# A change to a kernel

A Trainium2 kernel in Tile for eight cores. Each change is traced through the code before it is run; then its result is given, and at the end why.

## The inputs

From the reference program:

~~~python
D_MODEL = 1024
BATCH = 1
SEQ = 256
DEPTH = 2
MEM_LEN = 256
HEAD_DIM = 64
EPS = 1e-6
A_WIDTH = D_MODEL // 2
A_HEADS = A_WIDTH // HEAD_DIM
MOBA_BLOCK = 256
MOBA_TOPK = 3
MOBA_QCHUNK = 64
B_HEADS = 4
B_VW = D_MODEL // 4
B_DV = B_VW // B_HEADS
B_DK = B_DV // 2
B_KW = B_HEADS * B_DK
GATE_RANK = 16
GATE_TEMP = 16.0
GLA_CHUNK = 64
M_WIDTH = D_MODEL // 4
M_HEADS = 4
M_DH = M_WIDTH // M_HEADS
IN_SPLITS = (A_WIDTH, A_WIDTH, A_WIDTH, A_WIDTH,
             B_KW, B_KW, B_VW, B_VW, GATE_RANK,
             M_WIDTH, M_WIDTH)
IN_PROJ = sum(IN_SPLITS)
kernel_name = "hymba_moba_gla_mem_hybrid"
_drawn_inputs = setup_float32
def setup_float32(seed: int = 0) -> dict:
    key = jax.random.key(0)
    ks = jax.random.split(key, 16)
    f32 = jnp.float32
    def gain(k, shape):
        return 1.0 + 0.02 * jax.random.normal(k, shape, f32)
    return {
        "x": jax.random.normal(ks[0], (BATCH, SEQ, D_MODEL), f32),
        "mem": jax.random.normal(ks[1], (BATCH, MEM_LEN, D_MODEL), f32),
        "g_pre": gain(ks[2], (DEPTH, D_MODEL)),
        "w_in": jax.random.normal(ks[3], (DEPTH, D_MODEL, IN_PROJ), f32) * D_MODEL ** -0.5,
        "g_q_moba": gain(ks[4], (DEPTH, HEAD_DIM)),
        "g_k_moba": gain(ks[5], (DEPTH, HEAD_DIM)),
        "w_gate_up": jax.random.normal(ks[6], (DEPTH, GATE_RANK, B_KW), f32) * GATE_RANK ** -0.5,
        "b_gate_up": 0.1 * jax.random.normal(ks[7], (DEPTH, B_KW), f32),
        "g_gla_out": gain(ks[8], (DEPTH, B_DV)),
        "g_mem": gain(ks[9], (DEPTH, D_MODEL)),
        "w_mem_kv": jax.random.normal(ks[10], (DEPTH, D_MODEL, 2 * M_WIDTH), f32) * D_MODEL ** -0.5,
        "g_q_mem": gain(ks[11], (DEPTH, M_DH)),
        "g_k_mem": gain(ks[12], (DEPTH, M_DH)),
        "w_out": jax.random.normal(ks[13], (DEPTH, D_MODEL, D_MODEL), f32) * (D_MODEL * 2 * DEPTH) ** -0.5,
    }
def setup_float32(seed=0):
    import zlib
    import numpy as np
    out = dict(_drawn_inputs(seed))
    spreads = {}
    factors = {'mem': 2.72,
     'g_pre': 5.843,
     'g_q_moba': 8.0,
     'g_k_moba': 8.0,
     'w_gate_up': 2.781,
     'b_gate_up': 6.282,
     'g_gla_out': 8.0,
     'g_mem': 8.0,
     'g_q_mem': 8.0,
     'g_k_mem': 8.0}
    for name, (base, spread) in spreads.items():
        noise = np.random.default_rng([zlib.crc32(name.encode()), seed]).standard_normal(out[name].shape)
        drawn = base * np.exp(spread * noise) if base else spread * noise
        out[name] = __import__('jax').numpy.asarray(drawn.astype(out[name].dtype))
    for name, factor in factors.items():
        out[name] = (out[name] * factor).astype(out[name].dtype)
    return out
def setup_inputs():
    return {k: jnp.asarray(v).astype(jnp.bfloat16) for k, v in setup_float32(0).items()}
~~~

## The kernel

This version passes the check below.

~~~python
import numpy as np
import ml_dtypes
import concourse.bass as bass
from concourse import mybir
BF = mybir.dt.bfloat16
F32 = mybir.dt.float32
FR = mybir.dt.float32r
AF = mybir.ActivationFunctionType
OP = mybir.AluOpType
AX = mybir.AxisListType
EPS = 1e-6
GROUPS = [list(range(8))]
def input_shard_spec():
    return {}
def _levels():
    t = np.arange(128)
    mats, masks = [], []
    for s in (64, 32, 16, 8, 4, 2, 1):
        ref = (t // (2 * s)) * 2 * s + s - 1
        lo, hi = np.minimum(ref, t), np.maximum(ref, t)
        mats.append((t[:, None] > lo[None, :]) & (t[:, None] <= hi[None, :]))
        same = (t[:, None] // (2 * s)) == (t[None, :] // (2 * s))
        masks.append(same & ((t % (2 * s)) < s)[:, None] & ((t % (2 * s)) >= s)[None, :])
    masks.append(np.eye(128, dtype=bool))
    mats.append(np.zeros((128, 128), bool))
    mats.append(t[:, None] <= t[None, :])
    mats.append(t[:, None] > t[None, :])
    mats = np.stack(mats, 1).astype(np.uint8)
    half = np.zeros((128, 4, 2, 64), np.uint8)
    for n, m in enumerate(masks):
        g, b = n % 4, n // 4
        if n == 0:
            half[:, g, b] = m[:, 64:128]
        else:
            half[0:64, g, b] = m[0:64, 0:64]
            half[64:128, g, b] = m[64:128, 64:128]
    return mats.reshape(128, 1280), half.reshape(128, 512)
def _consts():
    mats, masks = _levels()
    i = np.arange(256)
    bias = np.zeros((8, 128, 384), np.float32)
    for h in range(8):
        b = np.where(i[None, :] <= i[:, None], (2.0 ** -(h + 1)) * i[None, :], -1e30)
        bias[h, :, 0:128] = b[0:128, 0:128]
        bias[h, :, 128:384] = b[128:256, :]
    bf = lambda a: a.astype(ml_dtypes.bfloat16)
    return bf(np.eye(128)), np.concatenate([mats, masks], axis=1), bf(bias)
def kernel(tc, ins, outs):
    ET = mybir.EngineType
    with tc.manual_schedule(engines={ET.PE, ET.Activation, ET.DVE}):
        _kernel(tc, ins, outs)
def _kernel(tc, ins, outs):
    nc = tc.nc
    out = outs[0]
    ident_np, pack_np, bias_np = _consts()
    ident_d = nc.inline_tensor(ident_np, name="cident")
    pack_d = nc.inline_tensor(pack_np, name="cpack")
    bias_d = nc.inline_tensor(bias_np, name="cbias")
    with tc.sbuf_pool(name="sb", bufs=1) as pool, tc.psum_pool(name="pu", bufs=1) as pu, tc.psum_pool(name="pq", bufs=1) as pq, tc.psum_pool(name="pt", bufs=1) as pt, tc.psum_pool(name="pm", bufs=4) as pm:
        def T(name, shape, dt=F32):
            return pool.tile(shape, dt, name=name)
        def M(shape, dt=F32):
            return pm.tile(shape, dt, name="m")
        def PU():
            return pu.tile([128, 2, 512], F32, name="U")
        def PQ():
            return pq.tile([128, 256], F32, name="qk")
        def PT():
            return pt.tile([128, 512], F32, name="tok")
        hot = T("hot", [128, 512], BF)
        nc.vector.memset(hot[:], 0.0)
        def warm(n, ps=None):
            ps = M([128, 512]) if ps is None else ps
            for _ in range(n):
                nc.tensor.matmul(ps[:], lhsT=hot[:, 0:128], rhs=hot[:, 0 : ps.shape[1]], start=True, stop=True)
        hpe = nc.tensor.snap(nc.tensor.partition_id() % 2)
        warm(5)
        ident_bf = T("ident_bf", [128, 128], BF)
        identb = ident_bf[:]
        x_s = T("x_s", [128, 2, 1024], BF)
        vec = T("vec", [16, 128], BF)
        vecm = T("vecm", [16, 128], BF)
        nc.sync.dma_start(out=x_s[:, 0, :], in_=ins["x"][0, 0:128, :])
        nc.scalar.dma_start(out=ident_bf[:], in_=ident_d[:, :])
        nc.sync.dma_start(out=x_s[:, 1, :], in_=ins["x"][0, 128:256, :])
        nc.scalar.dma_start(out=vec[:], in_=ins["g_pre"].rearrange("l (k p) -> (l k) p", p=128))
        nc.scalar.preload_act_table_set("natural_log_exp_and_others")
        ps_ = nc.sync.partition_id()
        pv_ = nc.vector.partition_id()
        hv = nc.vector.snap(pv_ % 2)
        hgs = nc.sync.snap(ps_ // 2)
        hgp = nc.gpsimd.snap(nc.gpsimd.partition_id() // 2)
        wgu = T("wgu", [16, 2, 32], BF)
        bgu = T("bgu", [128, 2, 32], BF)
        ggla = T("ggla", [128, 2, 64], BF)
        vec2 = T("vec2", [8, 64], BF)
        nc.gpsimd.dma_start(out=wgu[:], in_=ins["w_gate_up"].rearrange("l r c -> r l c")[:, :, bass.ds(hgp * 32, 32)])
        nc.gpsimd.dma_start(out=bgu[:], in_=ins["b_gate_up"][:, bass.ds(hgp * 32, 32)].partition_broadcast(128))
        WC = 608
        ZC, VA, GA, VG, GG, GM, AQ, AK, BQ, BK, MQ = 0, 32, 96, 160, 224, 288, 352, 416, 480, 512, 544
        wb = [T(f"wb{l}", [128, 8, WC], BF) for l in range(2)]
        wr0 = T("wr0", [128, 8, WC], FR)
        mem_s = T("mem_s", [128, 2, 1024], BF)
        wm = [T(f"wm{l}", [128, 8, 128], BF) for l in range(2)]
        woA = [T(f"woA{l}", [128, 8, 128], BF) for l in range(2)]
        woG = [T(f"woG{l}", [128, 4, 128], BF) for l in range(2)]
        pack = T("pack", [128, 1792], mybir.dt.uint8)
        bias = T("bias", [128, 384], BF)
        x_o = T("x_o", [128, 2, 128], BF)
        def load_w(l, names):
            w = ins["w_in"][l].rearrange("(k p) c -> p k c", p=128)
            segs = {
                "rb": (ZC, None, 16), "bq": (BQ, 2048 + 32 * hgs, 32), "bk": (BK, 2176 + 32 * hgs, 32),
                "mq": (MQ, 2832 + 64 * hgs, 64), "aq": (AQ, 64 * ps_, 64), "ak": (AK, 512 + 64 * ps_, 64),
                "va": (VA, 1024 + 64 * ps_, 64), "vg": (VG, 2304 + 64 * hgs, 64),
                "ga": (GA, 1536 + 64 * ps_, 64), "gg": (GG, 2560 + 64 * hgs, 64), "gm": (GM, 3088 + 64 * hgs, 64),
            }
            for nm in names.split():
                dst, c, n = segs[nm]
                sl = slice(2816, 2832) if c is None else bass.ds(c, n)
                nc.sync.dma_start(out=wb[l][:, :, dst : dst + n], in_=w[:, :, sl])
        def load_m(l):
            wmd = ins["w_mem_kv"][l].rearrange("(k p) c -> p k c", p=128)
            nc.sync.dma_start(out=wm[l][:, :, 0:64], in_=wmd[:, :, bass.ds(hgs * 64, 64)])
            nc.sync.dma_start(out=wm[l][:, :, 64:128], in_=wmd[:, :, bass.ds(hgs * 64 + 256, 64)])
        def load_o(l):
            wod = ins["w_out"][l]
            cs = bass.ds(ps_ * 128, 128)
            a = wod[0:512, :].rearrange("(r p) c -> p r c", p=64)[:, :, cs]
            nc.sync.dma_start(out=woA[l][0:64, :, :], in_=a)
            nc.sync.dma_start(out=woG[l][0:64, :, :], in_=wod[512:768, :].rearrange("(h p) c -> p h c", p=64)[:, :, cs])
            nc.sync.dma_start(out=woG[l][64:128, :, :], in_=wod[768:1024, :].rearrange("(h p) c -> p h c", p=64)[:, :, cs])
        load_w(0, "rb")
        nc.sync.dma_start(out=pack[:], in_=pack_d[:, :])
        load_w(0, "bq bk mq aq ak")
        nc.sync.dma_start(out=mem_s[:], in_=ins["mem"][0].rearrange("(t p) c -> p t c", p=128))
        nc.sync.dma_start(out=vecm[:], in_=ins["g_mem"].rearrange("l (k p) -> (l k) p", p=128))
        for n, nm in enumerate(("g_q_moba", "g_k_moba", "g_q_mem", "g_k_mem")):
            nc.sync.dma_start(out=vec2[2 * n : 2 * n + 2, :], in_=ins[nm][:, :])
        load_m(0)
        nc.sync.dma_start(out=bias[:], in_=bias_d[bass.ds(ps_, 1), :, :].squeeze(0))
        load_w(0, "va ga vg gg gm")
        load_w(1, "rb")
        nc.sync.dma_start(out=ggla[:], in_=ins["g_gla_out"][:, :].partition_broadcast(128))
        nc.sync.dma_start(out=x_o[:], in_=ins["x"][0].rearrange("(t p) c -> p t c", p=128)[:, :, bass.ds(ps_ * 128, 128)])
        load_o(0)
        load_m(1)
        load_w(1, "aq ak bq bk mq vg gg gm")
        def dup_o(l):
            nc.gpsimd.tensor_copy(woA[l][64:128, :, :], woA[l][0:64, :, :])
        epst = T("epst", [128, 1])
        nc.vector.memset(epst[:], EPS)
        ones2 = T("ones2", [128, 2], FR)
        nc.vector.memset(ones2[:].bitcast(F32), 1.0)
        blk = T("blk", [128, 128], FR)
        nc.vector.memset(blk[:].bitcast(F32), 0.0)
        nc.vector.memset(blk[0:64, 0:64].bitcast(F32), 1.0 / 64)
        nc.vector.memset(blk[64:128, 64:128].bitcast(F32), 1.0 / 64)
        flag = T("flag", [128, 1])
        fl2 = T("fl2", [128, 2])
        nc.vector.memset(fl2[:, 0:1], 0.0)
        nc.vector.memset(fl2[:, 1:2], 1.0)
        nc.vector.tensor_copy(flag[:], fl2[:, bass.ds(hv, 1)])
        vOz = T("vOz", [128, 2, 64], FR)
        nc.vector.memset(vOz[:].bitcast(F32), 0.0)
        ident = T("ident", [128, 128])
        identr = T("identr", [128, 128], FR)
        sel = T("sel", [128, 2, 4, 32], FR)
        nc.vector.memset(sel[:].bitcast(F32), 0.0)
        nc.vector.tensor_copy(identr[:], identb)
        nc.gpsimd.tensor_copy(ident[:], identb)
        for a in range(2):
            p = slice(32 * a, 32 * a + 32)
            nc.vector.tensor_copy(sel[p, a], ident_bf[p, 32 * a : 32 * a + 32].unsqueeze(1).to_broadcast([32, 4, 32]))
        junk = T("junk", [128, 1024], BF)
        def sumsq_rows(src, ss, t):
            nc.scalar.activation(junk[:], src[:, t, :], AF.Square, accum_out=ss[:, t : t + 1])
        ss_x = T("ss_x", [128, 2])
        sumsq_rows(x_s, ss_x, 0)
        vT_ps = M([128, 16], BF)
        nc.tensor.transpose(vT_ps[:], vec[:], ident_bf[0:16, 0:16])
        vT = T("vT", [128, 16])
        nc.vector.tensor_copy(vT[:], vT_ps[:])
        gown = T("gown", [128, 1])
        nc.vector.tensor_copy(gown[:], vT[:, bass.ds(pv_ + 8, 1)])
        def transposes(src, k2):
            ps = M([128, 2, 256], BF)
            for kk in range(2):
                k = 2 * k2 + kk
                for t in range(2):
                    nc.tensor.transpose(ps[:, kk, t * 128 : t * 128 + 128], src[:, t, k * 128 : k * 128 + 128], identb)
            return ps
        def conv(eng, a, b):
            (eng.copy if eng is nc.scalar else eng.tensor_copy)(wr0[:, :, a:b], wb[0][:, :, a:b])
        hT0 = T("hT0", [128, 8, 256], FR)
        r_ps = pt.tile([16, 256], F32, name="tok")
        def rank_in(ks):
            for k in ks:
                nc.tensor.matmul(r_ps[:], lhsT=wr0[:, k, 0:16], rhs=hT0[:, k, :], start=(k == 0), stop=(k == 7))
        for k2 in range(4):
            ps = transposes(x_s, k2)
            k = 2 * k2
            nc.vector.tensor_scalar_mul(hT0[:, k, :], ps[:, 0, :], vT[:, k : k + 1])
            if k2 == 0:
                conv(nc.vector, 0, 16)
            if k2 < 3:
                nc.scalar.mul(hT0[:, k + 1, :], ps[:, 1, :], vT[:, k + 1 : k + 2])
            else:
                nc.vector.tensor_scalar_mul(hT0[:, k + 1, :], ps[:, 1, :], vT[:, k + 1 : k + 2])
        rank_in(range(8))
        sumsq_rows(x_s, ss_x, 1)
        wguf = T("wguf", [16, 32], FR)
        nc.vector.tensor_copy(wguf[:], wgu[:, 0, :])
        r0 = T("r0", [16, 256], FR)
        nc.vector.tensor_copy(r0[:], r_ps[:])
        def head_gains_mm():
            ps = pt.tile([128, 24], BF, name="tok")
            nc.tensor.transpose(ps[0:64, 0:8], vec2[:], ident_bf[0:8, 0:8])
            nc.tensor.transpose(ps[:, 8:24], vecm[:], ident_bf[0:16, 0:16])
            return ps[0:64, 0:8], ps[:, 8:24]
        def head_gains(v2_ps, vm_ps):
            vTm = T("vTm", [128, 16])
            nc.vector.tensor_copy(vTm[:], vm_ps)
            v2 = T("v2", [64, 8])
            nc.vector.tensor_copy(v2[:], v2_ps)
            gqk = T("gqk", [64, 4])
            for a in range(2):
                nc.vector.scalar_tensor_tensor(
                    out=gqk[:, 2 * a : 2 * a + 2], in0=v2[:, 4 * a : 4 * a + 2], scalar=0.125,
                    in1=v2[:, 4 * a + 2 : 4 * a + 4], op0=OP.mult, op1=OP.mult)
            return gqk, vTm
        def gate_weight_a(l, ps=None):
            ps = M([16, 8, 128], BF) if ps is None else ps
            for k in range(8):
                nc.tensor.transpose(ps[:, k, :], wb[l][:, k, 0:16], identb)
            return ps
        def gate_weight_c(l, ps):
            rbT = T(f"rbT{l}", [16, 8, 128], BF)
            for h in range(2):
                nc.vector.tensor_copy(rbT[:, 4 * h : 4 * h + 4, :], ps[:, 4 * h : 4 * h + 4, :])
            return rbT
        def gate_weight_b(l, rbT, ps):
            for k in range(8):
                nc.tensor.matmul(ps[:, k, :], lhsT=rbT[:, k, :], rhs=wgu[:, l, :], start=True, stop=True)
            nc.scalar.copy(wb[l][:, :, 0:32], ps[:])
        def row_scales(ss, name):
            lnv = T(name + "ln", [128, 2])
            rr = T(name, [128, 2, 4])
            nc.scalar.activation(lnv[:], ss[:], AF.Ln, bias=epst[:], scale=1.0 / 1024)
            nc.vector.tensor_scalar(out=rr[:, :, 2], in0=ss[:], scalar1=EPS / 1024, scalar2=EPS * EPS, op0=OP.mult, op1=OP.add)
            nc.scalar.activation(rr[:, :, 0], lnv[:], AF.Exp, scale=-0.5)
            nc.scalar.activation(rr[:, :, 1], lnv[:], AF.Exp, scale=-1.0)
            nc.vector.tensor_scalar_mul(rr[:, :, 3], rr[:, :, 2], 32.0)
            return rr
        memT = T("memT", [128, 8, 256], FR)
        ss_m = T("ss_m", [128, 2])
        mkT = [T(f"mkT{l}", [128, 256], FR) for l in range(2)]
        mv = [T(f"mv{l}", [128, 2, 64], FR) for l in range(2)]
        msq, mvT, mrk = [None] * 2, [None] * 2, [None] * 2
        wmr = [T(f"wmr{l}", [128, 8, 128], FR) for l in range(2)]
        def mem_weights(l, half, eng):
            eng.tensor_tensor(
                out=wmr[l][:, :, 64 * half : 64 * half + 64], in0=wm[l][:, :, 64 * half : 64 * half + 64],
                in1=vTm[:, 8 * l : 8 * l + 8].unsqueeze(2).to_broadcast([128, 8, 64]), op=OP.mult)
        def mem_mm(l, ps=None):
            ps = M([128, 256]) if ps is None else ps
            for k in range(8):
                nc.tensor.matmul(ps[:], lhsT=wmr[l][:, k, :], rhs=memT[:, k, :], start=(k == 0), stop=(k == 7))
            return ps
        def mem_norm_a(l, ps):
            msq[l] = T(f"msq{l}", [128, 256], FR)
            nc.scalar.activation(msq[l][:], ps[:], AF.Square)
        def mem_vT(l, ps):
            mvT[l] = T(f"mvT{l}", [64, 256])
            nc.scalar.copy(mvT[l][:], ps[64:128, :])
        def mem_norm_mm(l, ps=None):
            ps = M([128, 256]) if ps is None else ps
            for t in range(2):
                nc.tensor.matmul(ps[:, t * 128 : t * 128 + 128], lhsT=e2m[:, t, :], rhs=identr[:], start=(t == 0), stop=False)
            nc.tensor.matmul(ps[:], lhsT=blk[:], rhs=msq[l][:], start=False, stop=True)
            return ps
        def mem_norm_b(l, ps):
            mrk[l] = T(f"mrk{l}", [64, 256])
            nc.scalar.activation(mrk[l][:], ps[0:64, :], AF.Ln)
            nc.scalar.activation(mrk[l][:], mrk[l][:], AF.Exp, scale=-0.5)
        def mem_kT(l, ps):
            nc.vector.scalar_tensor_tensor(out=mkT[l][64:128, :], in0=ps[0:64, :], scalar=gqk[:, 2 + l : 3 + l], in1=mrk[l][:], op0=OP.mult, op1=OP.mult)
        def mem_v_mm(l):
            ps = M([128, 2, 64])
            for t in range(2):
                nc.tensor.transpose(ps[:, t, :], mvT[l][:, t * 128 : t * 128 + 128], ident[0:64, 0:64])
            return ps
        def mem_v(l, ps):
            nc.vector.tensor_tensor(out=mv[l][:], in0=ps[:], in1=rr_m[:, :, 0:1].to_broadcast([128, 2, 64]), op=OP.mult)
        def mm8(dst, lhs, rhs, start=True, stop=True, ks=range(8)):
            for k in ks:
                nc.tensor.matmul(dst, lhsT=lhs(k), rhs=rhs(k), start=start and k == 0, stop=stop and k == 7)
        def trn(dst, a, ks=range(8)):
            mm8(dst, lambda k: wr0[:, k, a : a + 128], lambda k: hT0[:, k, :], ks=ks)
        def tok(s, i, ks=range(8)):
            if s.l == 0:
                mm8(s.U[:, i, VA:AQ], lambda k: hT0[:, k, i * 128 : i * 128 + 128], lambda k: wr0[:, k, VA:AQ], ks=ks)
                return
            a, b = ((VA, GG), (VA, VG), (VG, AQ))[i]
            mm8(s.Us[i][:, 0 : b - a], lambda k: s.hk(i, k), lambda k: s.w[:, k, a:b], ks=ks)
        class Layer:
            pass
        def prep(l, ss):
            s = Layer()
            s.l = l
            s.n = lambda a: f"{a}_{l}"
            n = s.n
            s.rr = row_scales(ss, n("rr"))
            s.e2b = T(n("e2b"), [128, 2, 128], FR)
            if l:
                nc.gpsimd.tensor_copy(s.e2b[:], s.rr[:, :, 2:3].to_broadcast([128, 2, 128]))
            if l == 0:
                prep_own(s)
            return s
        def prep_own(s):
            n = s.n
            s.ro = T(n("ro"), [128, 4])
            nc.vector.tensor_copy(s.ro[:], s.rr[:, bass.ds(hv, 1), :].squeeze(1))
            s.f0 = T(n("f0"), [128, 1])
            nc.vector.tensor_tensor(out=s.f0[:], in0=s.rr[:, 0, 1:2], in1=flag[:], op=OP.mult)
        def gate_exp(s):
            l, n = s.l, s.n
            zt = T(n("zt"), [128, 2, 32])
            for t in range(2):
                nc.vector.scalar_tensor_tensor(out=zt[:, t, :], in0=s.z[:, t, 0:32], scalar=s.rr[:, t, 0:1], in1=bgu[:, l, :], op0=OP.mult, op1=OP.add)
            za = T(n("za"), [128, 2, 32])
            nc.vector.scalar_tensor_tensor(out=za[:], in0=zt[:], scalar=-1.0, in1=zt[:], op0=OP.mult, op1=OP.min)
            nc.scalar.activation(za[:], za[:], AF.Exp)
            nc.scalar.activation(za[:], za[:], AF.Ln, bias=1.0)
            s.zt, s.za = zt, za
        def gate_in(s):
            s.z = M([128, 2, 32])
            for t in range(2):
                nc.tensor.matmul(s.z[:, t, :], lhsT=r0[:, t * 128 : t * 128 + 128], rhs=wguf[:], start=True, stop=True)
        def gate_la(s):
            n = s.n
            s.la = T(n("la"), [128, 32], FR)
            nc.vector.scalar_tensor_tensor(out=s.la[:], in0=s.zt[:, bass.ds(hv, 1), :].squeeze(1), scalar=0.0,
                                           in1=s.za[:, bass.ds(hv, 1), :].squeeze(1), op0=OP.min, op1=OP.subtract)
            s.la0 = T(n("la0"), [128, 32], FR)
            nc.vector.scalar_tensor_tensor(out=s.la0[:], in0=s.zt[:, 0, :], scalar=0.0, in1=s.za[:, 0, :], op0=OP.min, op1=OP.subtract)
        def decay_mm(s):
            s.E = M([128, 4, 128])
            for b in range(2):
                for g in range(4):
                    nc.tensor.matmul(s.E[32 * g : 32 * g + 32, b, :], lhsT=s.la[:], rhs=mats[:, 4 * b + g, :], start=True, stop=True)
            nc.tensor.matmul(s.E[0:32, 2, :], lhsT=s.la[:], rhs=mats[:, 8, :], start=True, stop=True)
            nc.tensor.matmul(s.E[0:32, 3, :], lhsT=s.la0[:], rhs=mats[:, 9, :], start=True, stop=True)
        def head_sq(s):
            s.sq = T(s.n("sq"), [128, 256], FR)
            nc.scalar.activation(s.sq[:], s.QK[:], AF.Square)
        def head_ss(s):
            s.ss_ps = M([128, 256])
            for t in range(2):
                nc.tensor.matmul(s.ss_ps[:, t * 128 : t * 128 + 128], lhsT=s.e2b[:, t, :], rhs=identr[:], start=(t == 0), stop=False)
            nc.tensor.matmul(s.ss_ps[:], lhsT=blk[:], rhs=s.sq[:], start=False, stop=True)
        def head_rs(s):
            s.rq = T(s.n("rq"), [128, 256])
            nc.scalar.activation(s.rq[:], s.ss_ps[:], AF.Ln)
            nc.scalar.activation(s.rq[:], s.rq[:], AF.Exp, scale=-0.5)
        def head_qk(s):
            s.qT = T(s.n("qT"), [64, 256], FR)
            s.kT = T(s.n("kT"), [64, 256], FR)
            nc.vector.scalar_tensor_tensor(out=s.qT[:], in0=s.QK[0:64, :], scalar=gqk[:, s.l : s.l + 1], in1=s.rq[0:64, :], op0=OP.mult, op1=OP.mult)
            nc.vector.tensor_tensor(out=s.kT[:], in0=s.QK[64:128, :], in1=s.rq[64:128, :], op=OP.mult)
        def own_evac(s):
            s.uo = T(s.n("uo"), [128, 128], FR)
            s.k0 = T(s.n("k0"), [32, 128])
            if s.l:
                nc.vector.tensor_copy(s.uo[:], s.UK[:, 0:128])
                nc.vector.tensor_copy(s.k0[:], s.UK[32:64, 128:256])
            else:
                nc.vector.tensor_copy(s.uo[:], s.UK[:, bass.ds(hv * 128, 128)])
                nc.vector.tensor_copy(s.k0[:], s.UK[32:64, 0:128])
        def rep_mm(s):
            s.rep = M([128, 2, 128])
            for a in range(2):
                nc.tensor.matmul(s.rep[:, a, :], lhsT=sel[0:64, a].rearrange("p g d -> p (g d)"), rhs=s.uo[0:64, :], start=True, stop=True)
        def mem_init(s):
            n = s.n
            s.P = [T(n(f"P{i}"), [128, w], BF) for i, w in enumerate((128, 256, 256))]
            s.nm = [T(n(f"nm{i}"), [128, 1]) for i in range(3)]
            s.Z = [T(n(f"Z{i}"), [128, 1]) for i in range(3)]
            s.rz = [T(n(f"rz{i}"), [128, 1]) for i in range(3)]
            s.sqm = T(n("sqm"), [128, 128], FR)
            s.rqm = T(n("rqm"), [128, 1])
            s.PTA = T(n("PTA"), [128, 3, 128], FR)
            s.PTM = T(n("PTM"), [128, 2, 128], FR)
            s.oAs = T(n("oAs"), [128, 2, 64], BF)
            s.oGM = T(n("oGM"), [128, 2, 64], BF)
        def mem_sq(s):
            nc.scalar.activation(s.sqm[64:128, :], s.uo[64:128, :], AF.Square)
        def mem_logits(s):
            if not hasattr(s, "SM"):
                s.SM = M([128, 264])
            nc.tensor.matmul(s.SM[:, 0:256], lhsT=s.uo[64:128, :], rhs=mkT[s.l][64:128, :], start=True, stop=True)
        def mem_ss(s):
            nc.tensor.matmul(s.SM[:, 256:258], lhsT=s.sqm[64:128, :], rhs=ones2[64:128, :], start=True, stop=True)
        def mem_max(s):
            nc.vector.tensor_reduce(out=s.nm[2][:], in_=s.SM[:, 0:256], op=OP.max, axis=AX.X, negate=True)
        def mem_rs(s):
            nc.scalar.activation(s.rqm[:], s.SM[:, 256:257], AF.Ln, bias=s.ro[:, 2:3], scale=1.0 / 64)
            nc.scalar.activation(s.rqm[:], s.rqm[:], AF.Exp, scale=-0.5)
        def mem_nm(s):
            nc.vector.tensor_tensor(out=s.nm[2][:], in0=s.nm[2][:], in1=s.rqm[:], op=OP.mult)
        def mem_exp(s):
            nc.scalar.activation(s.P[2][:], s.SM[:, 0:256], AF.Exp, scale=s.rqm[:], bias=s.nm[2][:], accum_out=s.Z[2][:])
        def decay_exp(s):
            s.X = T(s.n("X"), [128, 2, 128])
            nc.scalar.activation(s.X[:], s.E[:, 0:2, :], AF.Exp, scale=1.0 / 16)
        def decay_exp_c(s):
            s.Xc = T(s.n("Xc"), [32, 2, 128])
            nc.scalar.activation(s.Xc[:], s.E[0:32, 2:4, :], AF.Exp, scale=1.0 / 16)
        def decay_qk(s, which=(0, 1)):
            n = s.n
            if 0 in which:
                s.Fq = T(n("Fq"), [128, 2, 128], FR)
                s.Fk = T(n("Fk"), [128, 2, 128], FR)
            for a in which:
                F = (s.Fq, s.Fk)[a]
                nc.vector.tensor_tensor(out=F[:], in0=s.X[:], in1=s.rep[:, a : a + 1, :].to_broadcast([128, 2, 128]), op=OP.mult)
        def decay_qk_c(s):
            n = s.n
            s.Fc = T(n("Fc"), [32, 2, 128], FR)
            nc.gpsimd.tensor_tensor(out=s.Fc[:, 0, :], in0=s.Xc[:, 0, :], in1=s.uo[0:32, :], op=OP.mult)
            nc.gpsimd.tensor_tensor(out=s.Fc[:, 1, :], in0=s.Xc[:, 1, :], in1=s.k0[:], op=OP.mult)
        def own_values(s):
            for h in range(2):
                p = slice(64 * h, 64 * h + 64)
                nc.vector.tensor_scalar_mul(vOz[p, h, :], s.vgo(p), s.ro[p, 1:2])
        def a_values(s):
            s.vA = T(s.n("vA"), [128, 2, 64], FR)
            if s.l == 0:
                nc.vector.tensor_tensor(out=s.vA[:], in0=s.va, in1=s.rr[:, :, 0:1].to_broadcast([128, 2, 64]), op=OP.mult)
                return
            for t in range(2):
                nc.vector.tensor_scalar_mul(s.vA[:, t, :], s.vas[t], s.rr[:, t, 0:1])
        def cross_values(s):
            s.v0 = T(s.n("v0"), [128, 64], FR)
            nc.vector.tensor_scalar_mul(s.v0[:], s.vg0, s.f0[:])
        def views(s):
            s.gt = T(s.n("gt"), [128, 4, 64])
            s.ge = T(s.n("ge"), [128, 4, 64])
            if s.l == 0:
                U = s.U = PU()
                s.va, s.ga, s.vg0 = U[:, :, VA:GA], [U[:, t, GA:VG] for t in range(2)], U[:, 0, VG:GG]
                s.vgo = lambda p: U[p, bass.ds(hv, 1), VG:GG].squeeze(1)
                s.ggm = U[:, bass.ds(hv, 1), GG:AQ].squeeze(1)
                return
            s.Us = [PT(), PQ(), None]
            s.vas, s.ga = [u[:, 0:64] for u in s.Us[:2]], [u[:, 64:128] for u in s.Us[:2]]
            s.vg0 = s.Us[0][:, 128:192]
        def own_view(s):
            s.Us[2] = M([128, 192])
            s.vgo = lambda p: s.Us[2][p, 0:64]
            s.ggm = s.Us[2][:, 64:192]
        def gates_in(s, i):
            if i < 2:
                nc.vector.tensor_scalar(out=s.gt[:, i, :], in0=s.ga[i], scalar1=s.rr[:, i, 0:1], scalar2=-80.0, op0=OP.mult, op1=OP.max)
            else:
                nc.vector.tensor_scalar(out=s.gt[:, 2:4, :].rearrange("p a b -> p (a b)"), in0=s.ggm,
                                        scalar1=s.ro[:, 0:1], scalar2=-80.0, op0=OP.mult, op1=OP.max)
        def gates_act(s, i, c=slice(0, 4)):
            if i == 0:
                nc.scalar.activation(s.ge[:, c, :], s.gt[:, c, :], AF.Exp, scale=-1.0)
                if c.stop == 4:
                    nc.gpsimd.tensor_tensor(out=s.gt[:, 2, :], in0=s.gt[:, 2, :], in1=ggla[:, s.l, :], op=OP.mult)
            elif i == 1:
                nc.scalar.activation(s.ge[:, c, :], s.ge[:, c, :], AF.Ln, bias=1.0)
            elif i == 2:
                nc.scalar.activation(s.ge[:, c, :], s.ge[:, c, :], AF.Exp, scale=-1.0)
            else:
                if c.stop == 4:
                    nc.gpsimd.tensor_tensor(out=s.gt[:, 2:4, :], in0=s.gt[:, 2:4, :], in1=s.ge[:, 2:4, :], op=OP.mult)
                if c.start == 0:
                    for t in range(2):
                        nc.vector.scalar_tensor_tensor(out=s.gt[:, t, :], in0=s.gt[:, t, :], scalar=s.rz[t][:], in1=s.ge[:, t, :], op0=OP.mult, op1=OP.mult)
        def a_bias(s):
            if not hasattr(s, "SA"):
                s.SA = M([128, 512])
            nc.tensor.matmul(s.SA[:, 0:128], lhsT=identb, rhs=bias[:, 0:128], start=True, stop=False)
            nc.tensor.matmul(s.SA[:, 128:384], lhsT=identb, rhs=bias[:, 128:384], start=False, stop=False)
        def a_logits(s):
            nc.tensor.matmul(s.SA[:, 0:128], lhsT=s.qT[:, 0:128], rhs=s.kT[:, 0:128], start=False, stop=False)
            nc.tensor.matmul(s.SA[:, 128:384], lhsT=s.qT[:, 128:256], rhs=s.kT[:], start=False, stop=True)
        def a_max(s, i):
            a, b = ((0, 128), (128, 384))[i]
            nc.vector.tensor_reduce(out=s.nm[i][:], in_=s.SA[:, a:b], op=OP.max, axis=AX.X, negate=True)
        def a_exp(s, i):
            a, b = ((0, 128), (128, 384))[i]
            nc.scalar.activation(s.P[i][:], s.SA[:, a:b], AF.Exp, bias=s.nm[i][:], accum_out=s.Z[i][:])
        def score_mm(s, gg):
            if gg and s.l == 0:
                att = [PT()[:, 0:128], PQ()[:, 0:128]]
            else:
                s.att = PU()
                att = [s.att[:, 0, 0:128], s.att[:, 1, 0:128]]
            if gg == 0:
                s.attm = T(s.n("attm"), [128, 4, 2, 64], FR)
            for b in range(2):
                for g2 in range(2):
                    g = 2 * gg + g2
                    p = slice(32 * g, 32 * g + 32)
                    if g == 0 and b == 0:
                        nc.tensor.matmul(att[0][:, 0:64], lhsT=s.Fk[p, 0, :], rhs=s.Fq[p, 0, 64:128], start=True, stop=True)
                        continue
                    for h in range(2):
                        c = slice(64 * h, 64 * h + 64)
                        nc.tensor.matmul(att[g2][c, 64 * b : 64 * b + 64], lhsT=s.Fk[p, b, c], rhs=s.Fq[p, b, c], start=True, stop=True)
            return att
        def score_mask(s, gg, att):
            if gg == 0 or s.l:
                nc.vector.tensor_tensor(
                    out=s.attm[:, 2 * gg : 2 * gg + 2].rearrange("p g b i -> p g (b i)"), in0=s.att[:, :, 0:128],
                    in1=masks[:, 2 * gg : 2 * gg + 2].rearrange("p g b i -> p g (b i)"), op=OP.mult)
                return
            for g2 in range(2):
                g = 2 * gg + g2
                nc.vector.tensor_tensor(
                    out=s.attm[:, g].rearrange("p b i -> p (b i)"), in0=att[g2],
                    in1=masks[:, g].rearrange("p b i -> p (b i)"), op=OP.mult)
        def score_cross(s):
            ps = M([128, 128])
            nc.tensor.matmul(ps[:], lhsT=s.Fc[:, 1, :], rhs=s.Fc[:, 0, :], start=True, stop=True)
            s.attc_ps = ps
        def score_cross_out(s):
            s.attc = T(s.n("attc"), [128, 128], FR)
            nc.scalar.copy(s.attc[:], s.attc_ps[:])
        def gla_pv(s):
            s.oG = M([128, 64])
            nc.tensor.matmul(s.oG[:], lhsT=s.attc[:], rhs=s.v0[:], start=True, stop=False)
            nc.tensor.matmul(s.oG[64:128, :], lhsT=s.attm[:, 0, 0, :], rhs=vOz[:, 0, :], start=False, stop=False)
            for g in range(4):
                for b in range(2):
                    if g == 0 and b == 0:
                        continue
                    for h in range(2):
                        c = slice(64 * h, 64 * h + 64)
                        nc.tensor.matmul(s.oG[c, :], lhsT=s.attm[:, g, b, :], rhs=vOz[:, h, :], start=False, stop=(g == 3 and b == 1))
        def gla_norm(s):
            n = s.n
            gsq = T(n("gsq"), [128, 64])
            gss = T(n("gss"), [128, 1])
            s.gr = T(n("gr"), [128, 1])
            s.gss = gss
            nc.scalar.activation(gsq[:], s.oG[:], AF.Square, accum_out=gss[:])
        def gla_norm_b(s):
            gss = s.gss
            nc.scalar.activation(gss[:], gss[:], AF.Ln, bias=s.ro[:, 3:4], scale=1.0 / 64)
            nc.scalar.activation(s.gr[:], gss[:], AF.Exp, scale=-0.5)
        def gla_out(s):
            nc.vector.scalar_tensor_tensor(out=s.oGM[:, 0, :], in0=s.oG[:], scalar=s.gr[:], in1=s.gt[:, 2, :], op0=OP.mult, op1=OP.mult)
        def m_pt(s):
            ps = M([128, 2, 128], BF)
            for i in range(2):
                nc.tensor.transpose(ps[:, i, :], s.P[2][:, 128 * i : 128 * i + 128], identb)
            s.PTMp = ps
        def m_pt_c(s):
            nc.scalar.copy(s.PTM[:], s.PTMp[:])
        def m_pv(s):
            oM = M([128, 64])
            for t in range(2):
                nc.tensor.matmul(oM[:], lhsT=s.PTM[:, t, :], rhs=mv[s.l][:, t, :], start=(t == 0), stop=(t == 1))
            s.oM = oM
        def m_out(s):
            nc.vector.scalar_tensor_tensor(out=s.oGM[:, 1, :], in0=s.oM[:], scalar=s.rz[2][:], in1=s.gt[:, 3, :], op0=OP.mult, op1=OP.mult)
        def recips(s, i):
            nc.vector.reciprocal(s.rz[i][:], s.Z[i][:])
        def a_pt(s, i):
            ps = M([128, i + 1, 128], BF)
            for j in range(i + 1):
                nc.tensor.transpose(ps[:, j, :], s.P[i][:, 128 * j : 128 * j + 128], identb)
            nc.vector.tensor_copy(s.PTA[:, i : 2 * i + 1, :], ps[:])
        def a_pt_all(s):
            ps = M([128, 3, 128], BF)
            for n, (i, j) in enumerate(((0, 0), (1, 0), (1, 1))):
                nc.tensor.transpose(ps[:, n, :], s.P[i][:, 128 * j : 128 * j + 128], identb)
            nc.vector.tensor_copy(s.PTA[:], ps[:])
        def a_pv(s):
            oA = M([128, 2, 64])
            nc.tensor.matmul(oA[:, 0, :], lhsT=s.PTA[:, 0, :], rhs=s.vA[:, 0, :], start=True, stop=True)
            nc.tensor.matmul(oA[:, 1, :], lhsT=s.PTA[:, 1, :], rhs=s.vA[:, 0, :], start=True, stop=False)
            nc.tensor.matmul(oA[:, 1, :], lhsT=s.PTA[:, 2, :], rhs=s.vA[:, 1, :], start=False, stop=True)
            s.oA = oA
        def a_out(s):
            nc.vector.tensor_tensor(out=s.oAs[:], in0=s.oA[:], in1=s.gt[:, 0:2, :], op=OP.mult)
        def send(s, src, name):
            ps = M([128, 128], BF)
            nc.tensor.transpose(ps[:], src[:].rearrange("p a b -> p (a b)"), identb)
            r = T(s.n(name), [128, 128], BF)
            nc.vector.tensor_copy(r[:], ps[:])
            return r
        def exchange(s):
            n = s.n
            gA = T(n("gA"), [128, 8, 128], BF)
            gG = T(n("gG"), [128, 8, 128], BF)
            with tc.collective(replica_groups=GROUPS, shared_outs=[gA[:], gG[:]], sems=2) as cc:
                s0, s1 = cc.sems
                def send_a():
                    sA = send(s, s.oAs, "sA")
                    return cc.remote_dma_broadcast_einops(gA[:], sA[:], remote_sem=s0, repeat="R p f -> S p R f")
                def send_g():
                    sG = send(s, s.oGM, "sG")
                    return cc.remote_dma_broadcast_einops(gG[:], sG[:], remote_sem=s1, repeat="R p f -> S p R f")
                a_out(s)
                m_out(s)
                i0 = send_a()
                warm(1)
                gla_out(s)
                i1 = send_g()
                during_e1(s.l)
                for q, n, g in ((s0, i0, gA), (s1, i1, gG)):
                    cc.wait_inc(q, n, acquire=[g[:]])
            return gA, gG
        x1 = T("x1", [128, 2, 128])
        xr = T("xr", [128, 2, 128])
        xTo = T("xTo", [128, 2, 128])
        xTg = T("xTg", [128, 2, 128])
        late = Layer()
        def during_e1(l):
            if l == 1:
                xr_ps = M([128, 2, 128])
                for t in range(2):
                    nc.tensor.transpose(xr_ps[:, t, :], x1[:, t, :], ident[:])
                nc.scalar.copy(xr[:], xr_ps[:])
                return
            nc.vector.tensor_scalar_mul(xTg[:], xTo[:], gown[:])
            rbT = gate_weight_c(1, late.rbp)
            late.mps = mem_mm(1, pq.tile([128, 256], F32, name="qk"))
            mem_norm_a(1, late.mps)
            gate_weight_b(1, rbT, pt.tile([128, 8, 32], F32, name="tok"))
            mem_vT(1, late.mps)
        mats = T("mats", [128, 10, 128], FR)
        conv(nc.gpsimd, BQ, MQ)
        conv(nc.gpsimd, MQ, WC)
        for h in range(2):
            nc.gpsimd.tensor_copy(mats[:, 5 * h : 5 * h + 5, :].rearrange("p a b -> p (a b)"), pack[:, 640 * h : 640 * h + 640])
        masks = pack[:, 1280:1792].rearrange("p (g b i) -> p g b i", g=4, b=2)
        s = prep(0, ss_x)
        mem_init(s)
        s.QK = PQ()
        s.UK = M([128, 256])
        trn(s.UK[:], BQ, range(4))
        gate_in(s)
        trn(s.UK[:], BQ, range(4, 8))
        conv(nc.vector, AQ, AK)
        conv(nc.scalar, AK, BQ)
        gate_exp(s)
        nc.vector.tensor_copy(s.e2b[:], s.rr[:, :, 2:3].to_broadcast([128, 2, 128]))
        gate_la(s)
        own_evac(s)
        sumsq_rows(mem_s, ss_m, 0)
        trn(s.QK[:], AQ)
        mTp = [transposes(mem_s, 0)]
        decay_mm(s)
        head_sq(s)
        rep_mm(s)
        head_ss(s)
        gains = head_gains_mm()
        decay_exp(s)
        head_rs(s)
        nc.vector.tensor_copy(memT[:, 0:2, :], mTp[0][:])
        decay_qk(s)
        gqk, vTm = head_gains(*gains)
        mem_weights(0, 1, nc.gpsimd)
        mem_weights(0, 0, nc.vector)
        decay_exp_c(s)
        mTp.append(transposes(mem_s, 1))
        nc.scalar.copy(memT[:, 2:4, :], mTp[1][:])
        mem_sq(s)
        conv(nc.gpsimd, VA, GA)
        decay_qk_c(s)
        conv(nc.gpsimd, GA, VG)
        conv(nc.gpsimd, VG, GG)
        mTp.append(transposes(mem_s, 2))
        head_qk(s)
        nc.vector.tensor_copy(memT[:, 4:6, :], mTp[2][:])
        mTp.append(transposes(mem_s, 3))
        nc.scalar.copy(memT[:, 6:8, :], mTp[3][:])
        sumsq_rows(mem_s, ss_m, 1)
        warm(1, PT())
        at0 = score_mm(s, 0)
        a_bias(s)
        a_logits(s)
        warm(1, PT())
        mps = mem_mm(0)
        score_mask(s, 0, at0)
        a_max(s, 0)
        a_max(s, 1)
        rr_m = row_scales(ss_m, "rr_m")
        e2m = T("e2m", [128, 2, 128], FR)
        nc.vector.tensor_copy(e2m[:], rr_m[:, :, 2:3].to_broadcast([128, 2, 128]))
        conv(nc.vector, GM, AQ)
        conv(nc.vector, GG, GM)
        a_exp(s, 0)
        mem_norm_a(0, mps)
        a_exp(s, 1)
        mem_vT(0, mps)
        score_cross(s)
        score_cross_out(s)
        at1 = score_mm(s, 1)
        xT_ps = M([128, 256], BF)
        for t in range(2):
            nc.tensor.transpose(xT_ps[:, t * 128 : t * 128 + 128], x_o[:, t, :], identb)
        score_mask(s, 1, at1)
        views(s)
        nps = mem_norm_mm(0)
        mem_norm_b(0, nps)
        a_pt_all(s)
        tok(s, 0)
        mem_kT(0, mps)
        tok(s, 1, range(2))
        mem_logits(s)
        mem_ss(s)
        tok(s, 1, range(2, 8))
        mvp = mem_v_mm(0)
        nc.vector.tensor_copy(xTo[:].rearrange("p t c -> p (t c)"), xT_ps[:])
        mem_weights(1, 0, nc.gpsimd)
        mem_weights(1, 1, nc.gpsimd)
        mem_max(s)
        mem_rs(s)
        mem_nm(s)
        mem_exp(s)
        own_g, a_g = slice(2, 4), slice(0, 2)
        m_pt(s)
        late.rbp = gate_weight_a(1, pt.tile([16, 8, 128], BF, name="tok"))
        warm(2, PQ())
        for i in range(3):
            gates_in(s, i)
        gates_act(s, 0)
        m_pt_c(s)
        own_values(s)
        cross_values(s)
        a_values(s)
        mem_v(0, mvp)
        gla_pv(s)
        a_pv(s)
        for i in range(3):
            recips(s, i)
        gates_act(s, 1)
        gates_act(s, 2)
        m_pv(s)
        warm(2, PQ())
        gates_act(s, 3)
        dup_o(0)
        gla_norm(s)
        gla_norm_b(s)
        gA, gG = exchange(s)
        def out_proj(l, gA, gG, swap):
            px = [M([128, 128]) for _ in range(2)]
            mm = lambda o, a, b, **kw: nc.tensor.matmul(o, lhsT=(b if swap else a), rhs=(a if swap else b), **kw)
            for r in range(8):
                for t in range(2):
                    p = slice(64 * t, 64 * t + 64)
                    mm(px[t][:], woA[l][p, r, :], gA[p, r, :], start=(r == 0), stop=False)
            for t in range(2):
                for h in range(4):
                    mm(px[t][:], woG[l][:, h, :], gG[:, 2 * h + t, :], start=False, stop=(h == 3))
            return px
        px = out_proj(0, gA, gG, False)
        hs = T("hs", [128, 2, 2, 128], BF)
        hd = T("hd", [128, 2, 128])
        hT1 = [T(f"hT1{a}", [128, 2, 8, 128], BF) for a in "hl"]
        x1q = T("x1q", [128, 2, 128], FR)
        ssp = T("ssp", [128, 2])
        ssg = T("ssg", [128, 8, 2])
        hdst = [hT1[a][:, t, :, :] for a in range(2) for t in range(2)]
        with tc.collective(replica_groups=GROUPS, shared_outs=hdst + [ssg[:]], sems=5) as cc:
            inc = []
            def part(a, t, add):
                nc.vector.scalar_tensor_tensor(out=hs[:, a, t, :], in0=px[t][:], scalar=gown[:], in1=add, op0=OP.mult, op1=OP.add)
                inc.append(cc.remote_dma_broadcast_einops(hdst[2 * a + t], hs[:, a, t, :], remote_sem=cc.sems[2 * a + t], repeat="R p f -> S p R f"))
            for t in range(2):
                part(0, t, xTg[:, t, :])
                nc.gpsimd.tensor_tensor(out=hd[:, t, :], in0=xTg[:, t, :], in1=hs[:, 0, t, :], op=OP.subtract)
            warm(2, PU()[:, 0, :])
            nps = mem_norm_mm(1, pt.tile([128, 256], F32, name="tok"))
            mem_norm_b(1, nps)
            for t in range(2):
                nc.vector.tensor_tensor(out=x1[:, t, :], in0=px[t][:], in1=xTo[:, t, :], op=OP.add)
            nc.scalar.activation(x1q[:], x1[:], AF.Square)
            mvp = mem_v_mm(1)
            warm(3, PU()[:, 0, :])
            pss = M([128, 2, 2])
            for t in range(2):
                nc.tensor.matmul(pss[:, t, :], lhsT=x1q[:, t, :], rhs=ones2[:], start=True, stop=True)
            nc.scalar.copy(ssp[:], pss[:, :, 0])
            i2 = cc.remote_dma_broadcast_einops(ssg[:], ssp[:], remote_sem=cc.sems[4], repeat="R p f -> S p R f")
            for t in range(2):
                part(1, t, hd[:, t, :])
            mem_kT(1, late.mps)
            mem_v(1, mvp)
            warm(1)
            for n in (0, 1):
                cc.wait_inc(cc.sems[n], inc[n], acquire=[hdst[n]])
            cc.wait_inc(cc.sems[4], i2, acquire=[ssg[:]])
            for n in (2, 3):
                cc.wait_inc(cc.sems[n], inc[n], acquire=[hdst[n]])
        for ap in (wb[1][:, 0, VA : VA + 1], wb[1][:, 0, GA : GA + 1], woA[1][0:64, 0, 0:1], woG[1][:, 0, 0:1]):
            nc.vector.memset(ap, 0.0)
        load_w(1, "va ga")
        load_o(1)
        dup_o(1)
        w1 = wb[1]
        z, QK = M([128, 2, 32]), PQ()
        own = lambda a: (lambda k: hT1[a][:, bass.ds(hpe, 1), k, :].squeeze(1))
        for t in range(2):
            mm8(z[:, t, :], lambda k: hT1[0][:, t, k, :], lambda k: w1[:, k, 0:32])
        qk = QK[:].rearrange("p (t c) -> p t c", t=2)
        wqk = lambda k: w1[:, k, AQ:BQ]
        wuk = lambda k: w1[:, k, BQ:WC]
        mm8(qk, wqk, lambda k: hT1[0][:, :, k, :], stop=False)
        ss1 = T("ss1", [128, 2])
        nc.vector.tensor_reduce(out=ss1[:], in_=ssg[:].rearrange("p r t -> p t r"), op=OP.add, axis=AX.X)
        s = prep(1, ss1)
        s.QK, s.z, s.w = QK, z, w1
        own1 = own(0)
        s.hk = lambda i, k: own1(k) if i == 2 else hT1[0][:, i, k, :]
        mem_init(s)
        s.UK = M([128, 256])
        mm8(s.UK[:, 0:128], wuk, own(0))
        mm8(s.UK[32:64, 128:256], lambda k: w1[:, k, BK:MQ], lambda k: hT1[0][:, 0, k, :])
        gate_exp(s)
        prep_own(s)
        gate_la(s)
        own_evac(s)
        mm8(qk, wqk, lambda k: hT1[1][:, :, k, :], start=False)
        head_sq(s)
        decay_mm(s)
        decay_exp(s)
        head_ss(s)
        head_rs(s)
        rep_mm(s)
        decay_exp_c(s)
        UL = M([128, 128])
        mm8(UL[:], wuk, own(1))
        views(s)
        own_view(s)
        tok(s, 2)
        decay_qk(s, (0,))
        decay_qk_c(s)
        head_qk(s)
        decay_qk(s, (1,))
        nc.vector.tensor_tensor(out=s.uo[64:128, :], in0=UL[64:128, :], in1=s.uo[64:128, :], op=OP.add)
        mem_sq(s)
        a_bias(s)
        a_logits(s)
        at0 = score_mm(s, 0)
        mem_logits(s)
        mem_ss(s)
        score_cross(s)
        score_cross_out(s)
        a_max(s, 0)
        a_max(s, 1)
        a_exp(s, 0)
        a_exp(s, 1)
        score_mask(s, 0, at0)
        mem_max(s)
        mem_rs(s)
        tok(s, 1)
        at1 = score_mm(s, 1)
        gates_in(s, 2)
        own_values(s)
        score_mask(s, 1, at1)
        mem_nm(s)
        mem_exp(s)
        tok(s, 0, range(3))
        a_pt(s, 0)
        a_pt(s, 1)
        tok(s, 0, range(3, 8))
        m_pt(s)
        m_pt_c(s)
        cross_values(s)
        gates_in(s, 0)
        gates_in(s, 1)
        for i in range(3):
            recips(s, i)
        gates_act(s, 0, a_g)
        gates_act(s, 0, own_g)
        gla_pv(s)
        a_values(s)
        gates_act(s, 1, a_g)
        gates_act(s, 1, own_g)
        gates_act(s, 2, a_g)
        gla_norm(s)
        gates_act(s, 2, own_g)
        gates_act(s, 3, own_g)
        gla_norm_b(s)
        a_pv(s)
        m_pv(s)
        gates_act(s, 3, a_g)
        warm(2)
        gA, gG = exchange(s)
        po = out_proj(1, gA, gG, True)
        ob = [T(f"ob{t}", [128, 128], BF) for t in range(2)]
        fin = [T(f"fin{t}", [128, 8, 128], BF) for t in range(2)]
        with tc.collective(replica_groups=GROUPS, shared_outs=[fin[0][:], fin[1][:]], sems=2) as cc:
            inc = []
            for t in range(2):
                nc.vector.tensor_tensor(out=ob[t][:], in0=po[t][:], in1=xr[:, t, :], op=OP.add)
                inc.append(cc.remote_dma_broadcast_einops(fin[t][:], ob[t][:], remote_sem=cc.sems[t], repeat="R p f -> S p R f"))
            for t in range(2):
                cc.wait_inc(cc.sems[t], inc[t], acquire=[fin[t][:]])
        for t in range(2):
            eng = nc.sync if t == 0 else nc.scalar
            eng.dma_start(out=out[0, t * 128 : t * 128 + 128, :], in_=fin[t][:].rearrange("p r c -> p (r c)"))
~~~

## The check

Each version is built for the chip and then run in the instruction-level simulator with its race detector on. The run must end, and the outputs must be finite and agree with the reference within bounds. A version can fail by a data race, a semaphore race, a deadlock, NaN or inf, wrong values, a read of memory that it has not written, or a refusal by the build. The simulator fills memory that was never written with NaN and refuses most reads of bytes that still belong to an earlier tile. Tile gives a tile its slot at its first write; tiles of one tag take their slots in the order in which the code first writes them, while other ready work may be reordered; a deadlock over slots is found when the kernel is built.

## Change 1, to the kernel above

~~~diff
--- before.py
+++ after.py
@@ -608,9 +608,14 @@
                     sG = send(s, s.oGM, "sG")
                     return cc.remote_dma_broadcast_einops(gG[:], sG[:], remote_sem=s1, repeat="R p f -> S p R f")
                 a_out(s)
-                m_out(s)
+                if s.l:
+                    m_out(s)
                 i0 = send_a()
-                warm(1)
+                if s.l == 0:
+                    m_out(s)
+                    late.rbp = gate_weight_a(1, pt.tile([16, 8, 128], BF, name="tok"))
+                else:
+                    warm(1)
                 gla_out(s)
                 i1 = send_g()
                 during_e1(s.l)
@@ -633,7 +638,7 @@
             rbT = gate_weight_c(1, late.rbp)
             late.mps = mem_mm(1, pq.tile([128, 256], F32, name="qk"))
             mem_norm_a(1, late.mps)
-            gate_weight_b(1, rbT, pt.tile([128, 8, 32], F32, name="tok"))
+            late.rbT = rbT
             mem_vT(1, late.mps)
         mats = T("mats", [128, 10, 128], FR)
         conv(nc.gpsimd, BQ, MQ)
@@ -728,18 +733,17 @@
         mem_exp(s)
         own_g, a_g = slice(2, 4), slice(0, 2)
         m_pt(s)
-        late.rbp = gate_weight_a(1, pt.tile([16, 8, 128], BF, name="tok"))
-        warm(2, PQ())
+        warm(1, PQ())
         for i in range(3):
             gates_in(s, i)
         gates_act(s, 0)
         m_pt_c(s)
+        a_values(s)
+        cross_values(s)
         own_values(s)
-        cross_values(s)
-        a_values(s)
         mem_v(0, mvp)
+        a_pv(s)
         gla_pv(s)
-        a_pv(s)
         for i in range(3):
             recips(s, i)
         gates_act(s, 1)
@@ -778,18 +782,19 @@
             for t in range(2):
                 part(0, t, xTg[:, t, :])
                 nc.gpsimd.tensor_tensor(out=hd[:, t, :], in0=xTg[:, t, :], in1=hs[:, 0, t, :], op=OP.subtract)
+            gate_weight_b(1, late.rbT, pt.tile([128, 8, 32], F32, name="tok"))
             warm(2, PU()[:, 0, :])
-            nps = mem_norm_mm(1, pt.tile([128, 256], F32, name="tok"))
-            mem_norm_b(1, nps)
+            nps = mem_norm_mm(1, PU()[:, 1, 0:256])
+            mvp = mem_v_mm(1)
             for t in range(2):
                 nc.vector.tensor_tensor(out=x1[:, t, :], in0=px[t][:], in1=xTo[:, t, :], op=OP.add)
             nc.scalar.activation(x1q[:], x1[:], AF.Square)
-            mvp = mem_v_mm(1)
-            warm(3, PU()[:, 0, :])
+            warm(1, PU()[:, 0, :])
             pss = M([128, 2, 2])
             for t in range(2):
                 nc.tensor.matmul(pss[:, t, :], lhsT=x1q[:, t, :], rhs=ones2[:], start=True, stop=True)
             nc.scalar.copy(ssp[:], pss[:, :, 0])
+            mem_norm_b(1, nps)
             i2 = cc.remote_dma_broadcast_einops(ssg[:], ssp[:], remote_sem=cc.sems[4], repeat="R p f -> S p R f")
             for t in range(2):
                 part(1, t, hd[:, t, :])
@@ -805,7 +810,6 @@
             nc.vector.memset(ap, 0.0)
         load_w(1, "va ga")
         load_o(1)
-        dup_o(1)
         w1 = wb[1]
         z, QK = M([128, 2, 32]), PQ()
         own = lambda a: (lambda k: hT1[a][:, bass.ds(hpe, 1), k, :].squeeze(1))
@@ -887,6 +891,7 @@
         gates_act(s, 1, a_g)
         gates_act(s, 1, own_g)
         gates_act(s, 2, a_g)
+        dup_o(1)
         gla_norm(s)
         gates_act(s, 2, own_g)
         gates_act(s, 3, own_g)
~~~

### Trace

1. The diff, hunk by hunk.
   - `exchange`: for layer 0, `m_out` moves behind `send_a`, and `gate_weight_a(1, pt.tile(... name="tok"))` replaces `warm(1)`, so one "m" tile goes. Layer 1 keeps its order.
   - `during_e1`: `gate_weight_b` is replaced by `late.rbT = rbT`.
   - Layer 0 tail: the early `gate_weight_a` goes. `warm(2, PQ())` becomes `warm(1, PQ())`. The order becomes `a_values`, `cross_values`, `own_values`, and `a_pv` precedes `gla_pv`.
   - Second collective: `gate_weight_b` arrives on tag "tok". `mem_norm_mm(1, ...)` writes `PU()[:, 1, 0:256]` instead of a "tok" tile. `mem_v_mm(1)` moves up. `warm(3, ...)` becomes `warm(1, PU()[:, 0, :])`. `mem_norm_b(1, nps)` moves behind the copy into `ssp`.
   - `dup_o(1)` moves from after `load_o(1)` into layer 1's tail.

2. PSUM budget. `pu` holds [128, 2, 512] F32, which is 4096 bytes or 2 banks. `pq` and `pt` take one bank each, and `pm` takes four. The total is 8 of 8, and no pool changes. So "U" has one slot covering both banks, "tok" one, "qk" one and "m" four.

3. `exchange` in layer 0: does `late.rbp` exist before its read? `gate_weight_a` runs before `during_e1`, where `gate_weight_c(1, late.rbp)` reads it. It reads `wb[1][:, k, 0:16]`, filled by `load_w(1, "rb")`. Its tile is [16, 8, 128] BF, 2048 bytes, one bank. The previous "tok" tile is `att[0]` of `score_mm(s, 1)`, last read by `score_mask(s, 1, at1)`, far earlier on DVE. That closes it.

4. "m" tiles around the exchange. The new order is oA, oG, oM, sA, sG, px0, px1, mvp, pss, warm. oA, oG and oM take three slots before it, so sA takes the fourth slot. The older mvp and PTMp are read by `mem_v` and `m_pt_c`, both before `a_pv`. sG needs a slot that oA releases through `a_out`, which precedes it. px0 and px1 follow `gla_out` and `m_out`. With px0 and px1 live until `part(1, t, ...)`, mvp and pss take the other two slots, free once `gla_out` and the copies in `send` have run. The last `warm(1)` comes after `part(1, ...)` and `mem_v(1, mvp)`. No cycle appears among these.

5. Moving `m_out` behind `send_a`: `send_a` transposes `s.oAs` only. `s.oGM[:, 1, :]` from `m_out` and `s.oGM[:, 0, :]` from `gla_out` are both written before `send_g` reads `oGM`. The values are unaffected.

6. The layer 0 tail. `a_pv` needs `PTA` from `a_pt_all` and `vA` from `a_values`; both precede it. `gla_pv` needs `attc`, `v0`, `attm` and `vOz`, written before it by `score_cross_out`, `cross_values`, `score_mask` and `own_values`. oA and oG are separate tiles, and the Trainium skill's PSUM page makes a `first_mm` clear bits only in its own bank, so swapping them disturbs neither sum.

7. "tok" in the second collective. The `late.rbp` tile is read by `gate_weight_c` during the exchange, so the [128, 8, 32] F32 tile (1024 bytes) can take the slot. `nc.scalar.copy(wb[l][:, :, 0:32], ps[:])` reads it, and layer 1's first `PT()` comes later. `wb[1]` columns 0:32 are written before `mm8(z[:, t, :], ...)` reads them. No fault there.

8. "U" in the second collective. Each `PU()` call returns a new `pu.tile(..., name="U")`, and the pool has `bufs=1`. Three tiles follow in turn:
   - Ua: `warm(2, PU()[:, 0, :])`, never read, so it is released once its matmuls finish.
   - Ub: `nps = mem_norm_mm(1, PU()[:, 1, 0:256])`, read by `mem_norm_b`'s first activation, `nc.scalar.activation(mrk[l][:], ps[0:64, :], AF.Ln)`.
   - Uc: `warm(1, PU()[:, 0, :])`, whose first write needs Ub released.

   Does using bank 0 for Uc and bank 1 for Ub let them coexist? They are two tiles of one tag with one slot, and a slot is the whole two-bank tile. The column choice does not separate them, so Uc waits for the `Ln` that reads Ub.

9. Can that `Ln` run before Uc? The kernel body is under `tc.manual_schedule(engines={ET.PE, ET.Activation, ET.DVE})`, so those three engines are taken to keep the written order.
   - PE: matmuls of `mem_norm_mm`, transposes of `mem_v_mm`, the matmul on Uc, then the two `pss` matmuls.
   - ACT: the copy of `gate_weight_b`, `activation(x1q[:], x1[:], AF.Square)`, `nc.scalar.copy(ssp[:], pss[:, :, 0])`, then `mem_norm_b(1, nps)`.

   The ACT copy into `ssp` reads `pss`, whose matmuls stand behind Uc on PE. Uc waits for Ub's release, which waits for the `Ln`, which stands behind the copy on ACT. The cycle is Uc matmul → `Ln` on `nps` → copy of `pss` → `pss` matmul → Uc matmul.

10. Did the earlier version hold this cycle? There `nps` was a "tok" tile read at once by `mem_norm_b`, ahead of `x1q`, and both "U" tiles were warm-up targets without a reader. Neither `warm` waited on ACT. The cycle comes from moving `nps` into tag "U" together with delaying `mem_norm_b` past the `ssp` copy.

11. `dup_o(1)`: the gpsimd copy reads `woA[1][0:64]` after `load_o(1)` and writes `woA[1][64:128]` before `out_proj(1, ...)` reads it. SBUF-to-SBUF is legal on GpSimd. It closes.

12. Weighing. The only fault is the slot cycle of steps 8 and 9. It depends on no data or timing, only on program order for PE and ACT. The body of `manual_schedule` is not printed; if ACT could be reordered, the ready `Ln` could go ahead and break the cycle, but its argument names ACT and PE. The forecast is that the build finds a deadlock over the "U" slot before anything is simulated.

Verdict before the run: it deadlocks (chance of passing: 7 in 100).

### Result

The version deadlocked.

~~~text
concourse.bass_interp.DeadlockException: Deadlock detected!
Tile U_716 (needed by I-717, InstMatmult from kernel.py::75) is waiting for a slot of tag 'U' (without tag= or offset=, a tile's tag is its name) of pool 'pu' (bufs=1); all of that tag's slots are held by U_706.
If the tiles on a line above must be live at the same time, raise bufs= for their tag or give some of them another tag.
Core 0, ins I-719, InstMatmult from kernel.py::795 deadlocked waiting for instruction I-717, InstMatmult from kernel.py::75 to start in instruction I-719
Core 0, ins I-720, InstMatmult from kernel.py::795 deadlocked waiting for instruction I-719, InstMatmult from kernel.py::795 to start in instruction I-720
Core 0, ins I-721, InstTensorCopy from kernel.py::796 deadlocked waiting for instruction I-720, InstMatmult from kernel.py::795 to complete in instruction I-721
Core 0, ins I-721, InstTensorCopy from kernel.py::796 deadlocked waiting for instruction I-719, InstMatmult from kernel.py::795 to complete in instruction I-721
Core 0, ins I-723, InstActivation from kernel.py::284 deadlocked waiting for instruction I-721, InstTensorCopy from kernel.py::796 to start in instruction I-723
Core 0, ins I-724, InstActivation from kernel.py::285 deadlocked waiting for instruction I-723, InstActivation from kernel.py::284 to complete in instruction I-724
Core 0, ins I-725, InstRemoteDMABroadcastHostgenTriggerAnt from kernel.py::798 deadlocked waiting for instruction I-721, InstTensorCopy from kernel.py::796 to complete in instruction I-725
Core 0, ins I-727, InstRemoteDMABroadcastHostgenTriggerAnt from kernel.py::781 deadlocked waiting for instruction I-725, InstRemoteDMABroadcastHostgenTriggerAnt from kernel.py::798 to start in instruction I-727
Core 0, ins I-729, InstRemoteDMABroadcastHostgenTriggerAnt from kernel.py::781 deadlocked waiting for instruction I-727, InstRemoteDMABroadcastHostgenTriggerAnt from kernel.py::781 to start in instruction I-729
Core 0, ins I-730, InstTensorScal
~~~

## Trying a fix

Steps 8 and 9 found this: U_706 is `nps`, U_716 the last warm target. I-717 holds the `pss` matmuls (I-719, I-720), hence copy I-721 and the `Ln` I-723 that would free U_706. One shared "U" tile supplies both banks and keeps the delayed `mem_norm_b`.

~~~diff
--- before.py
+++ after.py
@@ -784,11 +784,12 @@
                 nc.gpsimd.tensor_tensor(out=hd[:, t, :], in0=xTg[:, t, :], in1=hs[:, 0, t, :], op=OP.subtract)
             gate_weight_b(1, late.rbT, pt.tile([128, 8, 32], F32, name="tok"))
-            warm(2, PU()[:, 0, :])
-            nps = mem_norm_mm(1, PU()[:, 1, 0:256])
+            u = PU()
+            warm(2, u[:, 0, :])
+            nps = mem_norm_mm(1, u[:, 1, 0:256])
             mvp = mem_v_mm(1)
             for t in range(2):
                 nc.vector.tensor_tensor(out=x1[:, t, :], in0=px[t][:], in1=xTo[:, t, :], op=OP.add)
             nc.scalar.activation(x1q[:], x1[:], AF.Square)
-            warm(1, PU()[:, 0, :])
+            warm(1, u[:, 0, :])
             pss = M([128, 2, 2])
             for t in range(2):
~~~

The last warm matmul needs no new slot. It writes bank 0 while `Ln` reads bank 1, so it does not wait for ACT, and its `first_mm` leaves the sums of `nps` alone. PSUM stays at 8 banks. The next "U" tile comes in layer 1's `score_mm`, after the `Ln` in reach of ACT. The "m", "tok" and "qk" orders show no second cycle; a hidden race or numerical fault elsewhere in the change remains the risk. Chance of passing: 90 in 100.

The patched version was refused by the build.

~~~text
(Matmult: I-362)Source Kernel "test_kernel:timed_kernel"File "kernel.py",line 351 [INTERNAL_ERROR] [NCC_IXCG864] ISA check failed - Please open a support ticket at https:/issues/new. You may also be able to obtain more information using the 'XLA_IR_DEBUG' and 'XLA_HLO_DEBUG' environment variables.
~~~

### A second try, on top of the first

The slot cycle is gone: no deadlock is named, and another fault that it hid stops the build. Line 351, counted from line 75 in `warm` and line 284 in `mem_norm_b`, is the `s.E[32 * g : 32 * g + 32, b, :]` matmul of `decay_mm`. Neither change nor first patch touches it; the message gives no rule. It is the first float32r matmul written at a start partition other than 0. The Trainium skill's PSUM page says float32r matmuls force col_grp=0xf, all four column groups, while this output takes one. Likely the ISA check refuses that pairing, though the starting version passed with this line, which counts against it. A repair has to give such outputs operands without the forced mask: plain float32 views of the same bytes. `score_mm` and `gla_pv` write at partition 64 the same way.

~~~diff
--- before.py
+++ after.py
@@ -349,5 +349,5 @@
             for b in range(2):
                 for g in range(4):
-                    nc.tensor.matmul(s.E[32 * g : 32 * g + 32, b, :], lhsT=s.la[:], rhs=mats[:, 4 * b + g, :], start=True, stop=True)
+                    nc.tensor.matmul(s.E[32 * g : 32 * g + 32, b, :], lhsT=s.la[:].bitcast(F32), rhs=mats[:, 4 * b + g, :].bitcast(F32), start=True, stop=True)
             nc.tensor.matmul(s.E[0:32, 2, :], lhsT=s.la[:], rhs=mats[:, 8, :], start=True, stop=True)
             nc.tensor.matmul(s.E[0:32, 3, :], lhsT=s.la0[:], rhs=mats[:, 9, :], start=True, stop=True)
@@ -512,5 +512,5 @@
                     for h in range(2):
                         c = slice(64 * h, 64 * h + 64)
-                        nc.tensor.matmul(att[g2][c, 64 * b : 64 * b + 64], lhsT=s.Fk[p, b, c], rhs=s.Fq[p, b, c], start=True, stop=True)
+                        nc.tensor.matmul(att[g2][c, 64 * b : 64 * b + 64], lhsT=s.Fk[p, b, c].bitcast(F32), rhs=s.Fq[p, b, c].bitcast(F32), start=True, stop=True)
             return att
         def score_mask(s, gg, att):
@@ -535,5 +535,5 @@
             s.oG = M([128, 64])
             nc.tensor.matmul(s.oG[:], lhsT=s.attc[:], rhs=s.v0[:], start=True, stop=False)
-            nc.tensor.matmul(s.oG[64:128, :], lhsT=s.attm[:, 0, 0, :], rhs=vOz[:, 0, :], start=False, stop=False)
+            nc.tensor.matmul(s.oG[64:128, :], lhsT=s.attm[:, 0, 0, :].bitcast(F32), rhs=vOz[:, 0, :].bitcast(F32), start=False, stop=False)
             for g in range(4):
                 for b in range(2):
@@ -542,5 +542,5 @@
                     for h in range(2):
                         c = slice(64 * h, 64 * h + 64)
-                        nc.tensor.matmul(s.oG[c, :], lhsT=s.attm[:, g, b, :], rhs=vOz[:, h, :], start=False, stop=(g == 3 and b == 1))
+                        nc.tensor.matmul(s.oG[c, :], lhsT=s.attm[:, g, b, :].bitcast(F32), rhs=vOz[:, h, :].bitcast(F32), start=False, stop=(g == 3 and b == 1))
         def gla_norm(s):
             n = s.n
~~~

If the forced column mask is what the build refuses, the four float32 forms remove it at every printed float32r matmul with an offset output. Shapes, bytes, banks and accumulation flags stay, so slots and sums should hold. The new risks are a refusal of the mixed float32 and float32r group in `oG`, or an ISA rule unrelated to the mask. The starting version's pass keeps the confidence low. Chance of passing: 42 in 100.

The patched version passed the check.

The run confirms that one shared "U" tile removes the slot cycle: a cure, with no change of order. The passing build, never run on a chip, does not confirm the second cause. The starting version passed with the same `lhsT=s.la[:]`, so a general ban on that form is contradicted, and the mask is a guess. For the same reason the second try's claim that a repair has to avoid the forced mask is not established, nor is it shown that the slot cycle had hidden this refusal. Whether the views mend a fault or only quiet the build's check stays open. The views give up float32r in four printed matmul lines, none tested alone.

## Why change 1 failed

A slot belongs to a whole tile and is held until that tile's last use, whichever bank that use touches; this comes from `bufs=1` and the message. `manual_schedule` keeps PE and ACT in written order. Before the change, `nps` was a "tok" tile with its `Ln` ahead of the `x1q` square, and neither warm-up tile in "U" had a reader.

The second message is a refusal at a line that change 1 left alone. The runs show that it went away with the float32 views, not which rule was broken. The Trainium skill's PSUM page gives the forced column mask of float32r as a matter of which partitions are cleared, and the starting version built with those outputs. So no rule for that refusal is established.

On a chip. The build stops while the instructions are being ordered, so no program exists and nothing reaches a chip.

The trace in hindsight. Steps 8 and 9 decided it, and both hold. Step 9 took it that the engines keep written order, which step 12 left open because the body of `manual_schedule` is not printed; the first message supports it for this case. The trace named no second fault, and the refusal after the first patch concerned a line outside the diff. Its acceptance of the moved `dup_o(1)`, of the swapped `a_pv` and `gla_pv` and of the delayed `m_out` agrees with the pass of the patched version, which keeps all three.

To carry over. When a change moves a PSUM result into a one-slot tag and delays its reader, list the next tile of that tag and check, in each manually ordered engine's order, that the reader does not stand behind work that waits for that next tile. When a later refusal names a line that the passing version already had, treat any rule inferred from that line alone as unproven.
